# A change to a kernel

A Trainium2 kernel in raw Bass. Each change is traced through the code before it is run; then its result is given, and at the end why.

## The inputs

From the reference program:

~~~python
D_MODEL = 1024
BATCH = 1
SEQ = 256
DEPTH = 2
DEC_BATCH = 8
DEC_SEQ = 1
PAST_LEN = 256
PAGE_SIZE = 128
N_A_LAYERS = DEPTH // 2
N_B_LAYERS = DEPTH - N_A_LAYERS
N_DENSE = (DEPTH + 1) // 2
N_MOE = DEPTH // 2
GLA_HEADS = 4
GLA_KEY_DIM = D_MODEL // 2
GLA_VAL_DIM = D_MODEL
GLA_DK = GLA_KEY_DIM // GLA_HEADS
GLA_DV = GLA_VAL_DIM // GLA_HEADS
GLA_GATE_RANK = 16
GLA_GATE_NORM = 16.0
GLA_CHUNK = 64
GLA_IN_DIM = 2 * GLA_KEY_DIM + 2 * GLA_VAL_DIM + GLA_GATE_RANK
SB_HEADS = 16
SB_HEAD_DIM = D_MODEL // SB_HEADS
SB_QBLOCK = 128
SB_BIAS_INIT = -7.0
D_FF = 2816
N_EXPERTS = 8
TOP_K = 2
D_FF_EXPERT = 3584
EPS = 1e-6
kernel_name = "yoco_gla_stickbreaking_adaln_decoder_step"
~~~

The reference program's inputs, by name, type and shape:

~~~text
x_prompt: float32 [1, 256, 1024]
x_sample: float32 [8, 1, 1024]
cache_k: float32 [20, 128, 16, 64]
cache_v: float32 [20, 128, 16, 64]
state_gla: float32 [1, 8, 4, 128, 256]
page_table: int32 [8, 2]
c_prompt: float32 [1, 1024]
c_sample: float32 [8, 1024]
ada_w: float32 [2, 1024, 6144]
ada_b: float32 [2, 6144]
norm_mix: float32 [2, 1024]
norm_ffn: float32 [2, 1024]
gla_w_in: float32 [1, 1024, 3088]
gla_w_gate2: float32 [1, 16, 512]
gla_b_gate: float32 [1, 512]
gla_norm: float32 [1, 256]
gla_w_out: float32 [1, 1024, 1024]
kv_norm: float32 [1024]
kv_ada_w: float32 [1024, 2048]
kv_ada_b: float32 [2048]
kv_w: float32 [1024, 2048]
sb_w_q: float32 [1, 1024, 1024]
sb_b: float32 [1, 16]
sb_w_out: float32 [1, 1024, 1024]
ffn_w_gate_up: float32 [1, 1024, 5632]
ffn_w_down: float32 [1, 2816, 1024]
moe_w_router: float32 [1, 1024, 8]
moe_b_router: float32 [1, 8]
moe_w_gate_up: float32 [1, 8, 1024, 7168]
moe_w_down: float32 [1, 8, 3584, 1024]
final_norm: float32 [1024]
final_ada_w: float32 [1024, 2048]
final_ada_b: float32 [2048]
~~~

## The kernel

This version passes the check below. Parts that the changes do not touch are left out, as marked.

~~~python
from contextlib import ExitStack
import concourse.bass as bass
from concourse import mybir
ALU = mybir.AluOpType
ACT = mybir.ActivationFunctionType
AX = mybir.AxisListType
F32 = mybir.dt.float32
F32R = mybir.dt.float32r
U32 = mybir.dt.uint32
I32 = mybir.dt.int32
P = 128
D = 1024
KC = D // P
TP = 256
NB = 8
T = TP + NB
TT = 3
TOK = [P, P, NB]
NC9 = 1 + NB
STRIP = 32
STRIPS = P // STRIP
GH, DK, DV, C = 4, 128, 256, 64
# ... lines 23 to 25 left out
SH, SD = 16, 64
PAGES = 2
FF, FE, NE = 2816, 3584, 8
FFC, FEC = FF // P, FE // P
DOWN_ROWS = -(-FFC // KC)
# ... lines 31 to 34 left out
RING = 3
UNITS = 4
QUART = 1024
# ... lines 38 to 46 stand in the diff
IN_OF = {MIX0: IN_GLA, FFN0: IN_FFN, MIX1: IN_Q, KV: IN_KV}
SHORT, SHORT_IN = list(IN_OF), list(IN_OF.values())
LONG_NO = {MIX0: 0, FFN1: 1, FINAL: 2}
ROOT_NO = {MIX0: 0, FFN0: 1, MIX1: 2, FFN1: 3, FINAL: 4}
SHIFT = {MIX0: 0, FFN0: 24, KV: 96, MIX1: 48, FFN1: 72, FINAL: 112}
SCALE = {MIX0: 8, FFN0: 32, KV: 104, MIX1: 56, FFN1: 80, FINAL: 120}
GAIN = {MIX0: 0, FFN0: 16, KV: 32, MIX1: 8, FFN1: 24, FINAL: 40}
GATE = {MIX0: 16, FFN0: 40, MIX1: 64, FFN1: 88}
# ... lines 55 to 61 left out
ADA_BANKS = [[banks for start, banks in ADA_GROUPS if start <= i][-1][i % 2] for i in range(len(ADA_ORDER))]
# ... lines 63 to 73 left out
SLOT_AT, BEFORE = [], []
for tile in STREAM:
    SLOT_AT.append(SLOT_AT[TILE_AT[STAYS[tile]]] if tile in STAYS else (SLOT_AT[-1] + 1) % RING if SLOT_AT else 0)
    BEFORE.append(max((n for n, s in enumerate(SLOT_AT[:-1]) if s == SLOT_AT[-1]), default=None))
# ... lines 78 to 91 stand in the diff
UNIT_AT = {t: 4 * n for n, t in enumerate(SPLIT)}
# ... lines 93 to 108 left out
def build(nc, A, O, cap=CAP):
    y_prompt, y_sample, k_prompt, v_prompt, gla_prompt, k_sample, v_sample, gla_sample = O
    ctx = ExitStack()
    with ctx:
        def sb(name, shape, dt=F32):
            return ctx.enter_context(nc.sbuf_tensor(name, shape, dt))
        def sem(name):
            return ctx.enter_context(nc.semaphore(name))
# ... lines 117 to 119 left out
        stage = ExitStack()
# ... lines 121 to 123 left out
        stage = ExitStack()
        e_ring = [stage.enter_context(nc.sbuf_tensor(f"e_ring{i}", [P, TILE], F32)) for i in range(2)]
# ... lines 126 to 139 left out
        ident = sb("ident", [P, P])
        ones = sb("ones", [P, P])
        neg_after = sb("neg_after", [P, P])
        before = sb("before", [P, P])
# ... lines 144 to 152 left out
        psum = ctx.enter_context(nc.psum_tensor("psum", [P, 8 * 512], F32))
        pb = [psum[:, i * 512:(i + 1) * 512] for i in range(8)]
        stages = ctx.enter_context(ExitStack())
        def st_sb(stage, name, shape, dt=F32):
            return stage.enter_context(nc.sbuf_tensor(name, shape, dt))
        hh = st_sb(stages, "hh", [P, KC, T], F32R)
        hl = st_sb(stages, "hl", [P, KC, T], F32R)
        stage = ExitStack()
# ... lines 161 to 163 left out
        def piece(at, shape, work=work):
# ... lines 165 to 173 left out
        crow, at = piece(0, [NC9, D])
        csilu, at = piece(at, [NC9, D])
        at = 0
        la, at = piece(at, [P, GH, T])
# ... lines 178 to 182 left out
        cum, at = piece(at, [P, 32, HALF])
        qd, at = piece(at, [P, 32, HALF])
        kd, at = piece(at, [P, 32, HALF])
        qo, at = piece(at, [P, 16, HALF])
        ko, at = piece(at, [P, 16, HALF])
        qe, at = piece(at, [P, GH, TP])
        dec, at = piece(at, [P, 16])
# ... lines 190 to 192 left out
        rT, at = piece(at, [GR, T])
        ktok, at = piece(at, [P, 2, GH * DK])
        st, at = piece(at, [P, 8, C])
# ... lines 196 to 199 left out
        k_rows, at = piece(at, [P, NB, DK])
        restart, _ = piece(at, [P, TP])
        rows_kv, at = piece(at, [P, 3 * P])
        ss_o, at = piece(at, [P, 2 * GH + 1])
# ... lines 204 to 211 left out
        stage = ExitStack()
# ... lines 213 to 217 left out
        stage = ExitStack()
        kvq = st_sb(stage, "kvq", [P, 24, T])
        work3 = st_sb(stage, "work3", [P, WORK3])
        kvtok, at = piece(0, [P, TT, 2 * D], work3)
        q_row, at = piece(at, [P, D], work3)
        q_rows = [h[:].rearrange("p k t -> p (k t)")[:, i * D:(i + 1) * D] for i in range(2)] + [q_row]
        p_buf, at = piece(at, [P, 2, 2, 384], work3)
        l_buf, at = piece(at, [P, 2, 2, 384], work3)
        zs, at = piece(at, [P, PAGES, NB, STRIP], work3)
        ls, at = piece(at, [P, PAGES, NB, SH], work3)
        own_v, at = piece(at, [P, 8, SD], work3)
        qs_tok, at = piece(at, [NB, D], work3)
        own, at = piece(at, [P, 8], work3)
        sel_own, at = piece(at, [P, STRIPS], work3)
# ... lines 232 to 244 left out
        stage = ExitStack()
# ... lines 246 to 267 left out
        e_ring += [st_sb(stage, "e_ring2", [P, TILE])] + [ring[slot] for slot in OLD_SLOTS]
        gathered = ExitStack()
        x_tok = st_sb(gathered, "x_tok", [P, 2, D])
# ... lines 271 to 280 stand in the diff
        square_sum = st_sb(gathered, "square_sum", [P, 2])
        squares_s = st_sb(gathered, "squares_s", [P, NB])
        gathered.close()
        last_kept = y_g[0:KC, 0:3 * P]
        back = [ring[0][:, t * 2 * D:(t + 1) * 2 * D].rearrange("p (c d) -> p c d", c=2) for t in range(2)]
# ... lines 286 to 292 stand in the diff
        stage.close()
        def sel(b):
            return ident[0:NB, b:b + 1].to_broadcast([NB, P])
        S = {}
# ... lines 297 to 318 left out
              "tile_used", "xe_turned", "xe_act_kept", "xe_dve_kept", "gate_up_kept", "e_silu", "turned",
# ... lines 320 to 343 left out
        lands, count = [], [0] * RING
# ... lines 345 to 347 left out
        e_loaded = new_loaded + [loaded[slot] for slot in OLD_SLOTS]
        E_LAND0 = [16 * 2, 16 * TT, 1] + [count[slot] for slot in OLD_SLOTS]
# ... lines 350 to 357 left out
        def quarter(raw, kind, j, ks=4):
# ... lines 359 to 363 left out
        def unit(v, kind, n, ks=4):
# ... lines 365 to 382 left out
        def landed(eng, kind, i):
# ... lines 384 to 394 stand in the diff
        def rows(w, lo, n, c0=0, c1=D):
            return w[lo:lo + n * P, c0:c1].rearrange("(k p) c -> p k c", p=P)
        @block.sync
        def _(eng):
# ... lines 399 to 401 left out
            for n, (kind, i) in enumerate(STREAM):
                dst, landing = ring[SLOT_AT[n]], loaded[SLOT_AT[n]]
# ... lines 404 to 409 left out
                if kind in ("k_cache", "v_cache"):
                    cache = A["cache_k" if kind == "k_cache" else "cache_v"].rearrange("n s h d -> n s (h d)")
                    for j in range(4):
                        b, page = 2 * i + j // 2, j % 2
                        eng.dma_start(dst[:, j * D:(j + 1) * D], cache[pages[b, page]]).then_inc(landing, 16)
                    continue
                c = i * 512
                if kind == "ada":
# ... lines 418 to 420 left out
                    eng.dma_start(cols8(dst), rows(w, 0, KC, c, c + 512)).then_inc(landing, 16)
# ... lines 422 to 426 left out
                elif kind == "ffn_down":
                    half, r = i // DOWN_ROWS, i % DOWN_ROWS
                    k = chunks_of(kind, i)
                    eng.dma_start(cols8(dst)[:, 0:k, :], rows(A["ffn_w_down"][0], r * D, k, half * 512,
                                                              half * 512 + 512)).then_inc(landing, 16)
                else:
                    w = {"gla_in": A["gla_w_in"][0], "gla_out": A["gla_w_out"][0], "kv": A["kv_w"],
                         "sb_q": A["sb_w_q"][0], "sb_out": A["sb_w_out"][0]}[kind]
# ... lines 435 to 454 stand in the diff
                if j >= E_RING - RING:
# ... lines 456 to 470 stand in the diff
            eng.memset(ones[:], 1.0).then_inc(S["consts"], 1)
            eng.memset(ident[:], 0.0).then_inc(S["consts"], 1)
            eng.memset(neg_ones[:], -1.0).then_inc(S["consts"], 1)
            eng.wait_ge(S["consts"], 3)
            eng.affine_select(out=ident[:], in_=ident[:], compare_op=ALU.not_equal, fill=1.0, base=0,
# ... lines 476 to 512 left out
            src = A["state_gla"][0].rearrange("b h k v -> b k h v")
            dst = gla_sample[0].rearrange("b h k v -> b k h v")
# ... lines 515 to 533 left out
            for g in range(STRIPS):
                lo, at0 = g * STRIP, g % 2 * 2 + g // 2
# ... lines 536 to 568 left out
            def expert_rows(e):
                eng.indirect_dma_start(xe_rows[:], None, h_rows,
# ... lines 571 to 579 stand in the diff
            eng.wait_ge(S["most_ready"], 1)
            busiest = eng.value_load(most[0:1, 0:1], min_val=0, max_val=T)
            with eng.If(busiest <= cap):
# ... lines 583 to 585 left out
                eng.wait_ge(S["rows_placed"], 5)
                eng.wait_ge(S["xe_turned"], 2)
                expert_rows(1)
                eng.nop().then_inc(S["y_kept_free"], 1)
                for e in range(NE):
# ... lines 591 to 593 left out
                    eng.wait_ge(S["y_e_kept"], e + 1)
                    send_outputs(expert_out[e * CAP:(e + 1) * CAP, :], y_e)
                    eng.wait_ge(S["y_g_kept"], e + 1)
                    send_outputs(expert_gated[e * CAP:(e + 1) * CAP, :], y_g)
                    eng.wait_ge(S["y_e_sent"], 64 * (e + 1))
                    if e < NE - 1:
                        eng.nop().then_inc(S["y_kept_free"], 1)
                eng.wait_ge(S["tile_used"], NE * PER_E)
# ... lines 602 to 616 left out
        def _(eng):
# ... lines 618 to 702 left out
            def free_bank(n):
                if n >= 4:
                    who, value = empt[n - 4]
# ... lines 706 to 919 left out
            def later_sums(g):
# ... lines 921 to 925 left out
                for a in range(2):
                    last = eng.matmul(pb[2 * (g % 2) + a][:, 256:384], neg_ones[:], lg[:, a, P:2 * P], start=False, stop=True,
                                      skip_group_check=True)
                last.then_inc(S["rc_done"], 1)
            def values(g):
# ... lines 931 to 933 left out
                to = [pb[4][a * SD:(a + 1) * SD, 0:TP] for a in range(2)]
# ... lines 935 to 1021 left out
            for t in range(TT):
                n = TOK[t]
                to = pb[5][0:n, t * NE:(t + 1) * NE]
# ... lines 1025 to 1037 left out
            eng.wait_ge(S["rows_placed"], 1)
# ... lines 1039 to 1041 left out
            for lo, hi, value in ((1, 4, 3), (4, NE, 4)):
                eng.wait_ge(S["rows_placed"], value)
# ... lines 1044 to 1049 left out
            with eng.If(busiest <= cap):
                eng.wait_ge(S["last_gains"], 1)
                for n, row in enumerate((mod[:, GATE[FFN1]:GATE[FFN1] + KC, 0], gain[:, FINAL, :, 0],
                                         mod[:, SHIFT[FINAL]:SHIFT[FINAL] + KC, 0])):
                    last = eng.transpose(pb[2][0:KC, n * P:(n + 1) * P], row, ident[:])
                last.then_inc(S["once_turned"], 1)
# ... lines 1056 to 1130 stand in the diff
                    t, a = i // 2, i % 2
                    for j in range(4):
                        last = eng.transpose(pb[i][:, j * P:(j + 1) * P], x[:, 4 * a + j, t * P:(t + 1) * P], ident[:])
# ... lines 1134 to 1147 left out
            with eng.Else():
                eng.wait_ge(S["expert_rows"], 16)
                eng.wait_ge(S["down_kept"], 1)
                for t in range(TT):
                    n = TOK[t]
                    last = eng.transpose(pb[4][0:NE, t * P:t * P + n], gate_tok[0:n, t, :], ident[0:n, 0:n])
                last.then_inc(S["gateT_done"], 1)
                eng.wait_ge(S["gateT_kept"], 1)
                for e in range(NE):
# ... lines 1157 to 1194 stand in the diff
                    if i == 0:
# ... lines 1196 to 1203 left out
        def _(eng):
# ... lines 1205 to 1209 left out
            def split(m, late=False):
# ... lines 1211 to 1213 left out
                ks = chunks_of(kind, i)
# ... lines 1215 to 1468 left out
            eng.copy(lg8[:], pb[4][0:NE, 0:T]).then_inc(S["lg_kept"], 1)
            def keep_h_tok(i):
                t, a = i // 2, i % 2
                eng.wait_ge(S["h_tok_turned"], i + 1)
                eng.copy(h_tok[0:TOK[t], t, a * 512:(a + 1) * 512], pb[6 + i % 2][0:TOK[t], :]).then_inc(S["h_tok_kept"], 1)
# ... lines 1474 to 1486 left out
            eng.preload_act_table_set("silu_and_others")
            eng.wait_ge(S["most_ready"], 1)
            busiest = eng.value_load(most[0:1, 0:1], min_val=0, max_val=T)
# ... lines 1490 to 1520 stand in the diff
                    eng.copy(x_tok[:, i // 2, i % 2 * 512:(i % 2 + 1) * 512], pb[i]).then_inc(S["once_kept"], 1)
# ... lines 1522 to 1536 left out
                link(eng.copy(y_e[0:NB, :], psum[0:NB, 5 * 512:7 * 512]))
                eng.dma_start(y_sample.rearrange("b s d -> (b s) d"), y_e[0:NB, :]).then_inc(S["y_stored"], 16)
            with eng.Else():
                eng.wait_ge(S["gateT_done"], 1)
                eng.copy(gateT[:], pb[4][0:NE, 0:T]).then_inc(S["gateT_kept"], 1)
# ... lines 1542 to 1551 stand in the diff
                    t, a = i // 2, i % 2
                    eng.wait_ge(S["y_turned"], i + 1)
                    eng.copy(ytok[0:TOK[t], t, a * 512:(a + 1) * 512], pb[4 + i % 2][0:TOK[t], :]).then_inc(S["y_kept"], 1)
        @block.vector
        def _(eng):
# ... lines 1557 to 1561 left out
            def split(m, late=False):
# ... lines 1563 to 1565 left out
                ks = chunks_of(kind, i)
# ... lines 1567 to 1569 left out
                eng.tensor_tensor(unit(w_lo, kind, m, ks), quarter(slot(kind, i), kind, m % 4, ks),
                                  unit(w_hi, kind, m, ks), ALU.subtract).then_inc(S["lo_ready"], 1)
# ... lines 1572 to 1578 left out
            def ada_add(i):
                o = ADA_ORDER[i]
                eng.wait_ge(S["ada_turned"], i + 1)
                to, got = mod[:, 4 * o:4 * o + 4, :], pb[ADA_BANKS[i]].rearrange("p (k g c) -> p k c g", k=4, c=STRIP)
# ... lines 1583 to 1604 left out
            def gain_half(a):
                ks = slice(4 * a, 4 * a + 4)
# ... lines 1607 to 1684 left out
            def add_to_x(got, k, gate, parted, value):
                xs, ts = x[:, k, TP:T], tmp8[:, k, :]
                eng.scalar_tensor_tensor(x[:, k, 0:TP], got[:, 0:TP], mod[:, gate + k, 0:1], x[:, k, 0:TP], ALU.mult, ALU.add)
                eng.tensor_tensor(ts, got[:, TP:T], mod[:, gate + k, 1:NC9], ALU.mult).then_inc(parted, 1)
                eng.wait_ge(parted, value)
                return eng.tensor_tensor(xs, xs, ts, ALU.add)
# ... lines 1691 to 1981 left out
            eng.tensor_copy(row_from[0:CAP, 0:1], pb[4][0:CAP, 0:1]).then_inc(S["rows_placed"], 1)
# ... lines 1983 to 1992 left out
            with eng.If(busiest <= cap):
# ... lines 1994 to 2004 left out
                link(eng.tensor_scalar(slot_sum[:], slot_sum[:], ELSEWHERE, None, ALU.add))
                eng.tensor_copy(row_back[:], slot_sum[:])
                eng.wait_ge(S["rows_found"], 2)
# ... lines 2008 to 2040 stand in the diff
                    link(eng.scalar_tensor_tensor(x_tok[:, t, :], back[t][:, 0, :], w1[:, t:t + 1], x_tok[:, t, :], ALU.mult, ALU.add))
# ... lines 2042 to 2063 left out
            with eng.Else():
                steps[0] = branched
                eng.tensor_tensor(gate_tok[:], hit[:], per_expert(w1[:, 0:TT]), ALU.mult)
# ... lines 2067 to 2093 stand in the diff
         (1, NB, GH, DK, DV)]
def kernel(**inputs):
# ... lines 2096 to 2105 left out
    outs = [nc.dram_tensor(f"out_{i}", s, F32, kind="ExternalOutput").ap() for i, s in enumerate(_OUTS)]
# ... lines 2107 to 2109 left out
~~~

## The check

Each version is built for the chip and then run in the instruction-level simulator with its race detector on. The run must end, and the outputs must be finite and agree with the reference within bounds. A version can fail by a data race, a semaphore race, a deadlock, NaN or inf, wrong values, a read of memory that it has not written, or a refusal by the build. The simulator fills memory that was never written with NaN and refuses most reads of bytes that still belong to an earlier tile.

## Change 1, to the kernel above

~~~diff
--- before.py
+++ after.py
@@ -38,9 +38,8 @@
 AHEAD = UNITS - 1
 CAP = 96
 ROUNDS = 3
-FULL, REST = 256, 128
+OUT = D // (ROUNDS + 1)
 E_RING = 6
-PAIR = 2
 TILE = 4096
 MIX0, FFN0, MIX1, KV, FFN1, FINAL = range(6)
 IN_GLA, IN_GLA_OUT, IN_FFN, IN_Q, IN_KV, IN_SB_OUT = range(6)
@@ -78,14 +77,14 @@
 BASE = SLOT_AT[-1] + 1
 OLD_SLOTS = [(BASE + j) % RING for j in range(RING)]
 LAST_IN = [max(n for n, s in enumerate(SLOT_AT) if s == slot) for slot in OLD_SLOTS]
-PER_E = 21
-PER_BODY = PAIR * PER_E
-UP_TILES = 14
-GROUPS = ((0, 4, FULL), (4, 4, FULL), (8, 4, FULL), (12, 2, REST))
-GROUP_CHUNKS = (8, 8, 8, 4)
-CHUNK0 = (0, 8, 16, 24)
-TURN_AT = {4: 0, 8: 1, 12: 2, 14: 3}
-ROWS_TURN_AT = 18
+HALVES = ((0, 512), (2048, 384))
+HALF_TILES = 4
+UP_TILES = 4 * HALF_TILES
+DOWN_CHUNKS = (4, 4, 4, 4, 3, 3, 3, 3)
+PER_E = UP_TILES + len(DOWN_CHUNKS)
+CHUNKS = ((0, 8), (8, 8), (16, 12))
+TURN_AT = {9: 0, 11: 1, 17: 2}
+ROWS_TURN_AT = 21
 WORK = 13 * 1024 + 96
 WORK3 = WORK - 3 * P - SH
 SPLIT = [t for t in STREAM if t[0] not in ("k_cache", "v_cache", "ada")]
@@ -271,10 +270,12 @@
         row_bc = st_sb(gathered, "row_bc", [P, 3, D])
         xe_rows = st_sb(gathered, "xe_rows", [CAP, D])
         xe = st_sb(gathered, "xe", [P, KC, CAP])
-        picks = st_sb(gathered, "picks", [P, NE * TT, CAP], F32R)
+        routing = ExitStack()
+        picks = st_sb(routing, "picks", [P, NE * TT, CAP], F32R)
+        routing.close()
         at = st_sb(gathered, "at", [P, FEC, CAP])
-        silu_e = st_sb(gathered, "silu_e", [P, ROUNDS * FULL])
-        act_e = st_sb(gathered, "act_e", [P, ROUNDS * FULL])
+        silu_e = st_sb(gathered, "silu_e", [P, ROUNDS * 512])
+        act_e = st_sb(gathered, "act_e", [P, ROUNDS * 512])
         y_e = st_sb(gathered, "y_e", [P, D])
         y_g = st_sb(gathered, "y_g", [P, D])
         gate_s = st_sb(gathered, "gate_s", [NB, 2, NB])
@@ -286,7 +287,6 @@
         back.append(ring[1][:, 0:2 * D].rearrange("p (c d) -> p c d", c=2))
         gate_bc = st_sb(stage, "gate_bc", [P, NE, T])
         gateT = st_sb(stage, "gateT", [NE, T])
-        silu_m = st_sb(stage, "silu_m", [P, 2, T])
         gated = st_sb(stage, "gated", [P, 2, T])
         act_m = st_sb(stage, "act_m", [P, FEC, T])
         ytok = st_sb(stage, "ytok", [P, TT, D])
@@ -384,11 +384,9 @@
             n = TILE_AT[kind, i]
             eng.wait_ge(loaded[SLOT_AT[n]], lands[n])
         def expert_landed(eng, it, j):
-            n = j % E_RING
-            eng.wait_ge(e_loaded[n], it * (PER_BODY // E_RING * 16) + (E_LAND0[n] + 16 * (j // E_RING + 1)))
+            eng.wait_ge(e_loaded[j % E_RING], it * (PER_E // E_RING * 16) + (E_LAND0[j % E_RING] + 16 * (j // E_RING + 1)))
         def expert_cols(j, k, lo, n):
-            i = j % PER_E
-            width = 512 if i in (12, 13) else D
+            width = 4 * HALVES[j // (2 * HALF_TILES)][1] if j < UP_TILES else D
             return e_ring[j % E_RING][:, k * width + lo:k * width + lo + n]
         def cols8(tile, n=512):
             return tile[:, 0:KC * n].rearrange("p (k c) -> p k c", k=KC)
@@ -435,20 +433,20 @@
                     eng.dma_start(cols8(dst), rows(w, 0, KC, c, c + 512)).then_inc(landing, 16)
             up, down = A["moe_w_gate_up"][0], A["moe_w_down"][0]
             def load(j, it):
-                e, i = j // PER_E, j % PER_E
-                dst = e_ring[j % E_RING]
-                expert = it * PAIR + e
-                if i < 12:
-                    s, half = i % 4 // 2, i % 2
-                    c = s * FE + i // 4 * D
-                    src = up[expert, half * 512:(half + 1) * 512, c:c + D].rearrange("(k p) c -> p k c", p=P)
-                elif i < UP_TILES:
-                    c = (i - 12) * FE + 3 * D
-                    return cols8(dst), up[expert, :, c:c + 512].rearrange("(k p) c -> p k c", p=P)
+                expert, i = it + j // PER_E, j % PER_E
+                if i < UP_TILES:
+                    lo, width = HALVES[i // (2 * HALF_TILES)]
+                    s, k = i % (2 * HALF_TILES) // HALF_TILES, i % HALF_TILES * 2
+                    n = 2
+                    c = s * FE + lo
+                    src = up[expert, k * P:(k + n) * P, c:c + 4 * width]
                 else:
-                    lo = (i - UP_TILES) * 512
-                    src = down[expert, lo:lo + 512, :].rearrange("(k p) c -> p k c", p=P)
-                return dst[:].rearrange("p (k c) -> p k c", k=4), src
+                    n = DOWN_CHUNKS[i - UP_TILES]
+                    lo = sum(DOWN_CHUNKS[:i - UP_TILES]) * P
+                    width = OUT
+                    src = down[expert, lo:lo + n * P, :]
+                return (e_ring[j % E_RING][:, 0:n * 4 * width].rearrange("p (k c) -> p k c", k=n),
+                        src.rearrange("(k p) c -> p k c", p=P))
             eng.wait_ge(S["kv_stored"], 16 * 6)
             eng.wait_ge(S["unit_used"], NU)
             for j in range(E_RING):
@@ -456,15 +454,15 @@
                     eng.wait_ge(*read_out(*STREAM[LAST_IN[j - (E_RING - RING)]]))
                 to, src = load(j, 0)
                 eng.dma_start(to, src).then_inc(e_loaded[j], 16)
-            with eng.Fori(0, NE // PAIR - 1) as it:
-                for j in range(E_RING, PER_BODY + E_RING):
+            with eng.Fori(0, NE - 1) as it:
+                for j in range(E_RING, PER_E + E_RING):
                     to, src = load(j, it)
-                    value = eng.snap(it * PER_BODY + (j - E_RING + 1))
+                    value = eng.snap(it * PER_E + (j - E_RING + 1))
                     eng.wait_ge(S["tile_used"], value)
                     eng.dma_start(to, src).then_inc(e_loaded[j % E_RING], 16)
-            for j in range(E_RING, PER_BODY):
-                to, src = load(j, NE // PAIR - 1)
-                eng.wait_ge(S["tile_used"], (NE // PAIR - 1) * PER_BODY + (j - E_RING + 1))
+            for j in range(E_RING, PER_E):
+                to, src = load(j, NE - 1)
+                eng.wait_ge(S["tile_used"], (NE - 1) * PER_E + (j - E_RING + 1))
                 eng.dma_start(to, src).then_inc(e_loaded[j % E_RING], 16)
         @block.gpsimd
         def _(eng):
@@ -571,9 +569,9 @@
                                        bass.IndirectOffsetOnAxis(row_from[0:CAP, e:e + 1], 0)).then_inc(S["expert_rows"], 16)
             def send_outputs(to, of):
                 to = to[:, :]
-                strip = of[CAP:P, 0:ROUNDS * FULL].rearrange("p (r c) -> p r c", r=ROUNDS)
-                eng.dma_start(to[:, 0:ROUNDS * FULL], of[0:CAP, 0:ROUNDS * FULL]).then_inc(S["y_e_sent"], 16)
-                eng.dma_start(to[:, ROUNDS * FULL:D].rearrange("(r p) c -> p r c", p=STRIP), strip).then_inc(S["y_e_sent"], 16)
+                strip = of[CAP:P, 0:ROUNDS * OUT].rearrange("p (r c) -> p r c", r=ROUNDS)
+                eng.dma_start(to[:, 0:ROUNDS * OUT], of[0:CAP, 0:ROUNDS * OUT]).then_inc(S["y_e_sent"], 16)
+                eng.dma_start(to[:, ROUNDS * OUT:D].rearrange("(r p) c -> p r c", p=STRIP), strip).then_inc(S["y_e_sent"], 16)
             eng.wait_ge(S["h_rows_sent"], 16 * TT)
             eng.wait_ge(S["rows_placed"], 2)
             expert_rows(0)
@@ -1056,75 +1054,76 @@
                 def turn_rows():
                     for a in range(2):
                         for k in range(4):
-                            last = eng.transpose(pb[a][:, k * CAP:(k + 1) * CAP], xe_rows[:, (4 * a + k) * P:(4 * a + k + 1) * P],
+                            last = eng.transpose(pb[3 + a][:, k * CAP:(k + 1) * CAP], xe_rows[:, (4 * a + k) * P:(4 * a + k + 1) * P],
                                                  ident[0:CAP, 0:CAP])
                         last.then_inc(S["xe_turned"], 1)
-                def turn(g):
-                    bank0, width = 3 * (g % 2), GROUPS[g][2]
-                    for c in range(GROUP_CHUNKS[g]):
-                        r, lo = c * P // width, c * P % width
-                        to = pb[bank0 + c // 4][:, c % 4 * CAP:(c % 4 + 1) * CAP]
+                def turn(part):
+                    lo, n = CHUNKS[part]
+                    bank0 = 0 if part == 2 else 6
+                    base, width = HALVES[lo // 16]
+                    for c in range(lo, lo + n):
+                        r, at0 = divmod(c * P - base, width)
+                        to = pb[bank0 + (c - lo) // 4][:, (c - lo) % 4 * CAP:((c - lo) % 4 + 1) * CAP]
                         if r < ROUNDS:
-                            last = eng.transpose(to, act_e[0:CAP, r * width + lo:r * width + lo + P], ident[0:CAP, 0:CAP])
+                            last = eng.transpose(to, act_e[0:CAP, r * width + at0:r * width + at0 + P], ident[0:CAP, 0:CAP])
                             continue
                         for s in range(ROUNDS):
-                            last = eng.transpose(to[:, s * STRIP:(s + 1) * STRIP], act_e[CAP:P, s * width + lo:s * width + lo + P],
+                            last = eng.transpose(to[:, s * STRIP:(s + 1) * STRIP], act_e[CAP:P, s * width + at0:s * width + at0 + P],
                                                  ident[CAP:P, CAP:P])
                     last.then_inc(S["turned"], 1)
                 def rounds(outs, tokens, j, k, width, first, stop, opens=(0, 1, 2)):
                     for r in range(ROUNDS):
                         start = first and r in opens
                         w, rest = expert_cols(j, k, r * width, width), expert_cols(j, k, ROUNDS * width, width)
-                        eng.matmul(outs[r][0:64, :], tokens[:, 0:64], w, start=start, stop=stop, skip_group_check=True)
-                        eng.matmul(outs[r][64:CAP, :], tokens[:, 64:CAP], w, start=start, stop=stop, skip_group_check=True)
+                        for g in range(ROUNDS):
+                            strip = slice(g * STRIP, (g + 1) * STRIP)
+                            eng.matmul(outs[r][strip, :], tokens[:, strip], w, start=start, stop=stop, skip_group_check=True)
                         last = eng.matmul(outs[r][CAP:P, :], tokens[:, r * STRIP:(r + 1) * STRIP], rest, start=start, stop=stop,
                                           skip_group_check=True)
                     return last
-                down_outs = [psum[:, (6 * 512 + r * FULL):(6 * 512 + (r + 1) * FULL)] for r in range(ROUNDS)]
+                down_outs = [psum[:, 6 * 512 + r * OUT:6 * 512 + (r + 1) * OUT] for r in range(ROUNDS)]
                 eng.wait_ge(S["expert_rows"], 16)
                 turn_rows()
                 eng.wait_ge(S["once_kept"], 1)
-                with eng.Fori(0, NE // PAIR) as it:
-                    for e in range(PAIR):
-                        def of(per, n):
-                            return it * (PAIR * per) + (e * per + n)
-                        eng.wait_ge(S["xe_act_kept"], of(1, 1))
-                        eng.wait_ge(S["xe_dve_kept"], of(1, 1))
-                        for i in range(PER_E):
-                            j = e * PER_E + i
-                            if i < UP_TILES:
-                                g = min(i // 4, 3)
-                                first, n_tiles, width = GROUPS[g]
-                                if i == first and g == 1:
-                                    eng.wait_ge(S["rows_placed"], 5)
-                                if i == first and g >= 2:
-                                    eng.wait_ge(S["at_act_kept"], of(4, g - 1))
-                                    eng.wait_ge(S["at_dve_kept"], of(3, g - 1))
-                                expert_landed(eng, it, j)
-                                s = (i - first) * 2 // n_tiles
-                                outs = [pb[3 * (g % 2) + r][:, s * FULL:s * FULL + width] for r in range(ROUNDS)]
-                                ks = range(KC) if n_tiles == 2 else range((i - first) % 2 * 4, (i - first) % 2 * 4 + 4)
-                                for n, k in enumerate(ks):
-                                    last = rounds(outs, xe[:, k, :], j, n, width, k == 0, k == KC - 1)
-                            else:
-                                i0 = i - UP_TILES
-                                if i0 == 0:
-                                    eng.wait_ge(S["y_kept_free"], of(1, 1))
-                                    eng.wait_ge(S["at_act_kept"], of(4, 3))
-                                    eng.wait_ge(S["at_dve_kept"], of(3, 3))
-                                if i0 == 6:
-                                    eng.wait_ge(S["at_act_kept"], of(4, 4))
-                                expert_landed(eng, it, j)
-                                for k in range(4):
-                                    c = 4 * i0 + k
-                                    last = rounds(down_outs, at[:, c, :], j, k, FULL, c == 0, c == FEC - 1, opens=(0, 2))
-                            last.then_inc(S["tile_used"], 1)
-                            if i in TURN_AT:
-                                eng.wait_ge(S["gate_up_kept"], of(4, TURN_AT[i] + 1))
-                                turn(TURN_AT[i])
-                            if i == ROWS_TURN_AT:
-                                eng.wait_ge(S["expert_rows"], it * (PAIR * 16) + (e * 16 + 32))
-                                turn_rows()
+                eng.wait_ge(S["rows_placed"], 5)
+                for e in range(NE):
+                    eng.wait_ge(S["xe_act_kept"], e + 1)
+                    eng.wait_ge(S["xe_dve_kept"], e + 1)
+                    for j in range(PER_E):
+                        if j < UP_TILES:
+                            half, s, tile = j // (2 * HALF_TILES), j % (2 * HALF_TILES) // HALF_TILES, j % HALF_TILES
+                            if tile == 0 and s == 0 and e + half >= 1:
+                                eng.wait_ge(S["e_silu"], 2 * e + half)
+                            if tile == 0 and s == 1 and e + half >= 1:
+                                eng.wait_ge(S["gate_up_kept"], 2 * e + half)
+                            expert_landed(eng, e, j)
+                            width = HALVES[half][1]
+                            outs = [pb[3 * s + r][:, 0:width] for r in range(ROUNDS)]
+                            for n in range(2):
+                                k = 2 * tile + n
+                                last = rounds(outs, xe[:, k, :], j, n, width, k == 0, k == KC - 1)
+                        else:
+                            i = j - UP_TILES
+                            if i in (0, 4):
+                                eng.wait_ge(S["at_act_kept"], 3 * e + 2 + i // 4)
+                                eng.wait_ge(S["at_dve_kept"], 3 * e + 2 + i // 4)
+                            expert_landed(eng, e, j)
+                            for k in range(DOWN_CHUNKS[i]):
+                                c = sum(DOWN_CHUNKS[:i]) + k
+                                last = rounds(down_outs, at[:, c, :], j, k, OUT, c == 0, c == FEC - 1, opens=(0, 2))
+                        last.then_inc(S["tile_used"], 1)
+                        if j in TURN_AT:
+                            part = TURN_AT[j]
+                            eng.wait_ge(S["gate_up_kept"], 2 * e + 1 + part // 2)
+                            if part == 0 and e >= 1:
+                                eng.wait_ge(S["y_e_kept"], e)
+                            if part == 1:
+                                eng.wait_ge(S["at_act_kept"], 3 * e + 1)
+                                eng.wait_ge(S["at_dve_kept"], 3 * e + 1)
+                            turn(part)
+                        if j == ROWS_TURN_AT:
+                            eng.wait_ge(S["expert_rows"], 16 * (e + 2))
+                            turn_rows()
                 eng.wait_ge(S["xe_act_kept"], NE + 1)
                 eng.wait_ge(S["xe_dve_kept"], NE + 1)
                 for i in range(4):
@@ -1157,38 +1156,34 @@
                     if e >= 2:
                         eng.wait_ge(S["gbc_kept"], e - 1)
                     eng.matmul(pb[6 + e % 2][:, 0:T], sel(e), gateT[:], start=True, stop=True).then_inc(S["gbc_done"], 1)
-                with eng.Fori(0, NE // PAIR) as it:
-                    for e in range(PAIR):
-                        def of(per, n):
-                            return it * (PAIR * per) + (e * per + n)
-                        for n in range(FEC):
-                            g = n // 8
-                            first, n_tiles, width = GROUPS[g]
-                            if n % 8 == 0:
-                                for i in range(first, first + n_tiles):
-                                    expert_landed(eng, it, e * PER_E + i)
+                with eng.Fori(0, NE) as it:
+                    for part in range(4):
+                        half, s = part // 2, part % 2
+                        tiles = range(part * HALF_TILES, (part + 1) * HALF_TILES)
+                        for j in tiles:
+                            expert_landed(eng, it, j)
+                        lo, n_chunks = ((0, 16), (16, 12))[half]
+                        for n in range(lo, lo + n_chunks):
                             if n >= 2:
-                                eng.wait_ge(S["pair_kept"], of(FEC, n - 1))
+                                eng.wait_ge(S["pair_kept" if s else "pair_silu"], it * FEC + (n - 1))
                             else:
-                                eng.wait_ge(S["down_kept"], of(56, 1))
-                            for s in range(2):
-                                for k in range(KC):
-                                    i = first + s * n_tiles // 2 + (k // 4 if n_tiles == 4 else 0)
-                                    w = expert_cols(e * PER_E + i, k % 4 if n_tiles == 4 else k, n % 8 * P, P)
-                                    last = eng.matmul(pb[2 * (n % 2) + s][:, 0:T], w, h[:, k, :], start=k == 0, stop=k == KC - 1)
-                                last.then_inc(S["gate_half_done" if s == 0 else "pair_done"], 1)
-                        eng.wait_ge(S["pair_kept"], of(FEC, FEC))
-                        for i in range(7):
-                            j = e * PER_E + UP_TILES + i
-                            expert_landed(eng, it, j)
-                            for dc in range(8):
-                                n = 8 * i + dc
-                                if n >= 4:
-                                    eng.wait_ge(S["down_kept"], of(56, n - 2))
-                                for k in range(4):
-                                    last = eng.matmul(pb[n % 4][:, 0:T], expert_cols(j, k, dc * P, P), act_m[:, 4 * i + k, :],
-                                                      start=k == 0, stop=k == 3)
-                                last.then_inc(S["down_done"], 1)
+                                eng.wait_ge(S["down_kept"], it * 64 + 1)
+                            for k in range(KC):
+                                last = eng.matmul(pb[2 * s + n % 2][:, 0:T], expert_cols(tiles[k // 2], k % 2, (n - lo) * P, P),
+                                                  h[:, k, :], start=k == 0, stop=k == KC - 1)
+                            last.then_inc(S["pair_done" if s else "gate_half_done"], 1)
+                    eng.wait_ge(S["pair_kept"], it * FEC + FEC)
+                    for i in range(8):
+                        j, c0 = UP_TILES + i, sum(DOWN_CHUNKS[:i])
+                        expert_landed(eng, it, j)
+                        for dc in range(8):
+                            n = 8 * i + dc
+                            if n >= 4:
+                                eng.wait_ge(S["down_kept"], it * 64 + (n - 2))
+                            for k in range(DOWN_CHUNKS[i]):
+                                last = eng.matmul(pb[n % 4][:, 0:T], expert_cols(j, k, dc * P, P), act_m[:, c0 + k, :],
+                                                  start=k == 0, stop=k == DOWN_CHUNKS[i] - 1)
+                            last.then_inc(S["down_done"], 1)
                 sum_squares(FINAL)
                 for i in range(2 * TT):
                     t, a = i // 2, i % 2
@@ -1490,31 +1485,33 @@
             with eng.If(busiest <= cap):
                 def keep_rows(count):
                     eng.wait_ge(S["xe_turned"], count)
-                    eng.copy(xe[:, 0:4, :], pb[0][:, 0:4 * CAP].rearrange("p (k c) -> p k c", k=4)).then_inc(S["xe_act_kept"], 1)
+                    eng.copy(xe[:, 0:4, :], pb[3][:, 0:4 * CAP].rearrange("p (k c) -> p k c", k=4)).then_inc(S["xe_act_kept"], 1)
                 eng.wait_ge(S["once_turned"], 1)
                 eng.copy(last_kept, pb[2][0:KC, 0:3 * P]).then_inc(S["once_kept"], 1)
                 eng.wait_ge(S["once_kept"], 1)
                 eng.dma_start(last_rows.rearrange("n (k p) -> k n p", p=P),
                               last_kept.rearrange("k (n p) -> k n p", n=3)).then_inc(S["last_sent"], 16)
                 keep_rows(1)
-                with eng.Fori(0, NE // PAIR) as it:
-                    for e in range(PAIR):
-                        def of(per, n):
-                            return it * (PAIR * per) + (e * per + n)
-                        for g, (first, n_tiles, width) in enumerate(GROUPS):
-                            eng.wait_ge(S["tile_used"], of(PER_E, first + n_tiles))
-                            if g >= 1:
-                                eng.wait_ge(S["gate_up_kept"], of(4, g))
-                            gates = psum[:, 3 * (g % 2) * 512:3 * (g % 2 + 1) * 512].rearrange("p (r c) -> p r c", r=ROUNDS)
-                            eng.activation(silu_e[:, 0:ROUNDS * width].rearrange("p (r c) -> p r c", r=ROUNDS), gates[:, :, 0:width],
-                                           ACT.Silu).then_inc(S["e_silu"], 1)
-                            eng.wait_ge(S["turned"], of(4, g + 1))
-                            eng.copy(at[:, CHUNK0[g]:CHUNK0[g] + 4, :], pb[3 * (g % 2)][:, 0:4 * CAP]
-                                     .rearrange("p (k c) -> p k c", k=4)).then_inc(S["at_act_kept"], 1)
-                        keep_rows(of(2, 3))
-                        eng.wait_ge(S["tile_used"], of(PER_E, PER_E))
-                        eng.wait_ge(S["y_kept_free"], of(1, 1))
-                        eng.copy(y_e[:, 0:ROUNDS * FULL], psum[:, 6 * 512:6 * 512 + ROUNDS * FULL]).then_inc(S["y_e_kept"], 1)
+                def keep_turned(bank, lo):
+                    return eng.copy(at[:, lo:lo + 4, :], pb[bank][:, 0:4 * CAP].rearrange("p (k c) -> p k c", k=4))
+                with eng.Fori(0, NE) as it:
+                    for half in range(2):
+                        width = HALVES[half][1]
+                        eng.wait_ge(S["tile_used"], it * PER_E + (half * 2 + 1) * HALF_TILES)
+                        if half == 1:
+                            eng.wait_ge(S["gate_up_kept"], it * 2 + 1)
+                        eng.activation(silu_e[:, 0:ROUNDS * width].rearrange("p (r c) -> p r c", r=ROUNDS),
+                                       psum[:, 0:ROUNDS * 512].rearrange("p (r c) -> p r c", r=ROUNDS)[:, :, 0:width],
+                                       ACT.Silu).then_inc(S["e_silu"], 1)
+                        for part in ((0, 1), (2,))[half]:
+                            eng.wait_ge(S["turned"], it * 3 + (part + 1))
+                            if part == 2:
+                                keep_turned(2, 24)
+                            keep_turned((6, 6, 0)[part], CHUNKS[part][0]).then_inc(S["at_act_kept"], 1)
+                    keep_rows(it * 2 + 3)
+                    eng.wait_ge(S["tile_used"], it * PER_E + PER_E)
+                    eng.wait_ge(S["y_kept_free"], it + 1)
+                    eng.copy(y_e[:, 0:ROUNDS * OUT], psum[:, 6 * 512:6 * 512 + ROUNDS * OUT]).then_inc(S["y_e_kept"], 1)
                 eng.preload_act_table_set("sqrt_and_others")
                 for i in range(4):
                     eng.wait_ge(S["once_turned"], i + 2)
@@ -1542,10 +1539,14 @@
                 for e in range(NE):
                     eng.wait_ge(S["gbc_done"], e + 1)
                     eng.copy(gate_bc[:, e, :], pb[6 + e % 2][:, 0:T]).then_inc(S["gbc_kept"], 1)
-                with eng.Fori(0, NE // PAIR) as it:
-                    for n in range(PAIR * FEC):
-                        eng.wait_ge(S["gate_half_done"], it * (PAIR * FEC) + (n + 1))
-                        eng.activation(silu_m[:, n % 2, :], pb[2 * (n % 2)][:, 0:T], ACT.Silu).then_inc(S["pair_silu"], 1)
+                with eng.Fori(0, NE) as it:
+                    for n in range(FEC):
+                        if n == 0:
+                            eng.wait_ge(S["down_kept"], it * 64 + 1)
+                        eng.wait_ge(S["gate_half_done"], it * FEC + (n + 1))
+                        eng.activation(act_m[:, n, :], pb[n % 2][:, 0:T], ACT.Silu).then_inc(S["pair_silu"], 1)
+                        if n in (15, FEC - 1):
+                            eng.nop().then_inc(S["tile_used"], HALF_TILES)
                 eng.wait_ge(S["experts_done"], 1)
                 norm(FINAL, splits=False)
                 for i in range(6):
@@ -2008,33 +2009,32 @@
                 eng.tensor_copy(row_from[0:CAP, 1:NE], pb[3][0:CAP, 2:2 * NE].rearrange("p (e n) -> p e n", n=2)[:, :, 0]).then_inc(S["rows_placed"], 1)
                 def keep_rows(count):
                     eng.wait_ge(S["xe_turned"], count)
-                    eng.tensor_copy(xe[:, 4:KC, :], pb[1][:, 0:4 * CAP].rearrange("p (k c) -> p k c", k=4)).then_inc(S["xe_dve_kept"], 1)
+                    eng.tensor_copy(xe[:, 4:KC, :], pb[4][:, 0:4 * CAP].rearrange("p (k c) -> p k c", k=4)).then_inc(S["xe_dve_kept"], 1)
                 def gate_rows():
-                    most_cols = ROUNDS * FULL
+                    most_cols = ROUNDS * OUT
                     eng.tensor_tensor(y_g[0:CAP, 0:most_cols], y_e[0:CAP, 0:most_cols], row_bc[0:CAP, 0, 0:most_cols], ALU.mult)
                     strip = [v[CAP:P, 0:most_cols].rearrange("p (r c) -> p r c", r=ROUNDS) for v in (y_g, y_e)]
                     return eng.tensor_tensor(strip[0], strip[1], row_bc[CAP:P, 0, most_cols:D].unsqueeze(1)
-                                             .to_broadcast([STRIP, ROUNDS, FULL]), ALU.mult)
+                                             .to_broadcast([STRIP, ROUNDS, OUT]), ALU.mult)
                 keep_rows(2)
                 eng.wait_ge(S["last_spread"], 48)
-                with eng.Fori(0, NE // PAIR) as it:
-                    for e in range(PAIR):
-                        def of(per, n):
-                            return it * (PAIR * per) + (e * per + n)
-                        for g, (first, n_tiles, width) in enumerate(GROUPS):
-                            eng.wait_ge(S["tile_used"], of(PER_E, first + n_tiles))
-                            eng.wait_ge(S["e_silu"], of(4, g + 1))
-                            ups = psum[:, 3 * (g % 2) * 512:3 * (g % 2 + 1) * 512].rearrange("p (r c) -> p r c", r=ROUNDS)
-                            by_round = lambda v: v[:, 0:ROUNDS * width].rearrange("p (r c) -> p r c", r=ROUNDS)
-                            eng.tensor_tensor(by_round(act_e), by_round(silu_e), ups[:, :, FULL:FULL + width],
-                                              ALU.mult).then_inc(S["gate_up_kept"], 1)
-                            if GROUP_CHUNKS[g] > 4:
-                                eng.wait_ge(S["turned"], of(4, g + 1))
-                                eng.tensor_copy(at[:, CHUNK0[g] + 4:CHUNK0[g] + 8, :], pb[3 * (g % 2) + 1][:, 0:4 * CAP]
-                                                .rearrange("p (k c) -> p k c", k=4)).then_inc(S["at_dve_kept"], 1)
-                        keep_rows(of(2, 4))
-                        eng.wait_ge(S["y_e_kept"], of(1, 1))
-                        gate_rows().then_inc(S["y_g_kept"], 1)
+                with eng.Fori(0, NE) as it:
+                    for half in range(2):
+                        width = HALVES[half][1]
+                        by_round = lambda v: v[:, 0:ROUNDS * width].rearrange("p (r c) -> p r c", r=ROUNDS)
+                        eng.wait_ge(S["tile_used"], it * PER_E + (half + 1) * 2 * HALF_TILES)
+                        eng.wait_ge(S["e_silu"], it * 2 + (half + 1))
+                        eng.tensor_tensor(by_round(act_e), by_round(silu_e),
+                                          psum[:, 3 * 512:6 * 512].rearrange("p (r c) -> p r c", r=ROUNDS)[:, :, 0:width],
+                                          ALU.mult).then_inc(S["gate_up_kept"], 1)
+                        for part in ((0, 1), (2,))[half]:
+                            eng.wait_ge(S["turned"], it * 3 + (part + 1))
+                            lo = CHUNKS[part][0] + 4
+                            eng.tensor_copy(at[:, lo:lo + 4, :], pb[(7, 7, 1)[part]][:, 0:4 * CAP]
+                                            .rearrange("p (k c) -> p k c", k=4)).then_inc(S["at_dve_kept"], 1)
+                    keep_rows(it * 2 + 4)
+                    eng.wait_ge(S["y_e_kept"], it + 1)
+                    gate_rows().then_inc(S["y_g_kept"], 1)
                 for t in range(2):
                     eng.wait_ge(S[f"y_back{t}"], 32)
                     eng.wait_ge(S["once_kept"], 5)
@@ -2067,27 +2067,24 @@
                 link(eng.tensor_tensor(slot_of_hit[:, 0, :, :], hit2[:], per_expert(w2[:, 0:TT]), ALU.mult))
                 eng.tensor_tensor(gate_tok[:], gate_tok[:], slot_of_hit[:, 0, :, :], ALU.add).then_inc(S["down_kept"], 1)
                 eng.wait_ge(S["gbc_kept"], NE)
-                with eng.Fori(0, NE // PAIR) as it:
-                    for e in range(PAIR):
-                        def of(per, n):
-                            return it * (PAIR * per) + (e * per + n)
-                        for n in range(FEC):
-                            eng.wait_ge(S["pair_done"], of(FEC, n + 1))
-                            eng.tensor_tensor(gated[:, n % 2, :], pb[2 * (n % 2) + 1][:, 0:T], gate_bc[:, it * PAIR + e, :],
-                                              ALU.mult).then_inc(S["gated_ready"], 1)
-                            eng.wait_ge(S["gated_ready"], of(FEC, n + 1))
-                            eng.wait_ge(S["pair_silu"], of(FEC, n + 1))
-                            eng.tensor_tensor(act_m[:, n, :], silu_m[:, n % 2, :], gated[:, n % 2, :],
-                                              ALU.mult).then_inc(S["pair_kept"], 1)
-                            if n % 8 == 7 or n == FEC - 1:
-                                eng.nop().then_inc(S["tile_used"], GROUPS[n // 8][1])
-                        for n in range(56):
-                            eng.wait_ge(S["down_done"], of(56, n + 1))
-                            eng.wait_ge(S["down_kept"], of(56, n + 1))
-                            add_to_x(pb[n % 4], n % 8, GATE[FFN1], S["down_part"], of(56, n + 1)).then_inc(S["down_kept"], 1)
-                            if n % 8 == 7:
-                                eng.nop().then_inc(S["tile_used"], 1)
-                eng.wait_ge(S["down_kept"], NE * 56 + 1)
+                with eng.Fori(0, NE) as it:
+                    for n in range(FEC):
+                        eng.wait_ge(S["pair_done"], it * FEC + (n + 1))
+                        eng.tensor_tensor(gated[:, n % 2, :], pb[2 + n % 2][:, 0:T], gate_bc[:, it, :],
+                                          ALU.mult).then_inc(S["gated_ready"], 1)
+                        eng.wait_ge(S["gated_ready"], it * FEC + (n + 1))
+                        eng.wait_ge(S["pair_silu"], it * FEC + (n + 1))
+                        eng.tensor_tensor(act_m[:, n, :], act_m[:, n, :], gated[:, n % 2, :],
+                                          ALU.mult).then_inc(S["pair_kept"], 1)
+                        if n in (15, FEC - 1):
+                            eng.nop().then_inc(S["tile_used"], HALF_TILES)
+                    for n in range(64):
+                        eng.wait_ge(S["down_done"], it * 64 + (n + 1))
+                        eng.wait_ge(S["down_kept"], it * 64 + (n + 1))
+                        add_to_x(pb[n % 4], n % 8, GATE[FFN1], S["down_part"], it * 64 + (n + 1)).then_inc(S["down_kept"], 1)
+                        if n % 8 == 7:
+                            eng.nop().then_inc(S["tile_used"], 1)
+                eng.wait_ge(S["down_kept"], NE * 64 + 1)
                 eng.nop().then_inc(S["experts_done"], 1)
                 norm(FINAL)
 _OUTS = [(1, TP, D), (NB, 1, D), (1, TP, SH, SD), (1, TP, SH, SD), (1, 1, GH, DK, DV), (NB, 1, SH, SD), (NB, 1, SH, SD),
~~~

### Trace

1. The hunks, in order.
 - Constants: `OUT` = 1024 // 4 = 256. `HALVES` replaces `GROUPS`. `PER_E` = 16 + 8 = 24. `TURN_AT` is {9: 0, 11: 1, 17: 2} and `ROWS_TURN_AT` is 21.
 - SBUF: `picks` moves to a closed stack `routing`, `silu_e` and `act_e` grow from 768 to 1536 columns, and `silu_m` goes.
 - `expert_landed`, `expert_cols`: one expert per trip.
 - sync: `load` and its loops over `e_ring` and `tile_used`.
 - gpsimd: `send_outputs` uses `OUT`.
 - tensor, If: `turn_rows` moves from `pb[0]`, `pb[1]` to `pb[3]`, `pb[4]`. `turn` uses banks 6, 7, then 0 to 2. The expert loop is unrolled, and the `rows_placed` wait moves.
 - tensor, Else: four parts, banks 0 to 3.
 - scalar and vector: matching copies, counts and `tile_used` nops.

2. Loads. Up tiles hold 2 × 2048 = 4096 columns in half 0 and 2 × 1536 = 3072 in half 1. Down tiles hold 4 × 1024 or 3 × 1024. All fit `TILE` = 4096. Chunks are 4·4 + 4·3 = 28 = `FEC`. In the loop j runs 6 to 29, so for `it` = 6 the last loads are expert 7, tiles 0 to 5; the tail then loads j = 6 to 23 of expert 7. `PER_E // E_RING * 16` = 64 per trip, and 24 / 6 is whole, so slots repeat. The counts close.

3. SBUF. `picks` is 24·96·4 = 9216 bytes; it now shares bytes with what follows, where `at` alone is 10752. Growth of `silu_e` and `act_e` is 6144 bytes, less than the 9216 released. Can `at` overwrite `picks` in use? `at` is first written after `turned`, which the tensor queue raises after its routing matmuls, and matmuls complete in order. Other readers of `picks`, if any, are in omitted lines.

4. Chunk arithmetic in `turn`. Part 1, c = 12: divmod(1536, 512) = (3, 0), so the strip branch reads `act_e[CAP:P, s*512 ...]`. Part 2, c = 16: 2048 − 2048 = 0, r = 0; c = 25: 1152 / 384 = 3, the strip branch. Banks for part 2 are 0, 1, 2, four chunks each. Scalar keeps bank 2 (24 to 27) and bank 0 (16 to 19), vector keeps bank 1 (20 to 23). This closes.

5. Steady state in the If branch, e = 1. Gate half 0 writes banks 0 to 2 after `e_silu` >= 2. The part-2 copies out of these banks were awaited in e = 0 by `at_act_kept` >= 3 and `at_dve_kept` >= 3 at i = 4. Up half 0 writes banks 3 to 5 after `gate_up_kept` >= 2 and after `xe_act_kept`, `xe_dve_kept` >= 2, which cover the row copies from banks 3 and 4. Turn 0 at j = 9 writes banks 6 and 7 after `y_e_kept` >= 1. Turn 1 waits for `at_act_kept` and `at_dve_kept` >= 4. Down at i = 0 waits for 5. `turn_rows` at j = 21 follows `gate_up_kept` >= 4 at j = 17, so the ups of half 1 have been read.

6. Does `act_e` half 1 overwrite half 0 too early? Vector waits for `turned` >= 3·it + 2 before its half-1 multiply, so no. `silu_e` half 1 waits for `gate_up_kept` >= 2·it + 1, and the next half 0 comes after `turned` >= 3·it + 3, which follows the second multiply.

7. Down PSUM. Rounds 0 and 1 share bank 6; `opens=(0, 2)` starts only round 0 there, on each of the four quadrants. The Trainium skill's PSUM page gives the zero region as bank × quadrants written, so round 1 finds clear bits and overwrites. Strips at 0, 32, 64 and 96 are legal column tiles.

8. The first trip, before the loop. The new code is `eng.wait_ge(S["expert_rows"], 16)`, `turn_rows()`, `eng.wait_ge(S["once_kept"], 1)`, `eng.wait_ge(S["rows_placed"], 5)`. `turn_rows` now writes `pb[3 + a][:, k * CAP:(k + 1) * CAP]`, so columns 0 to 383 of banks 3 and 4. Who last uses bank 3? Vector does: `eng.tensor_copy(row_from[0:CAP, 1:NE], pb[3][0:CAP, 2:2 * NE]...)`, which increments `rows_placed`. Column 0 of `row_from` comes earlier, from `pb[4]`.

9. Which count is the `pb[3]` copy? gpsimd issues `expert_rows(0)`, which reads `row_from[0:CAP, 0:1]`, after `rows_placed` >= 2, and `expert_rows(1)`, which reads column 1, after `rows_placed` >= 5. The tensor engine waits for 3 and 4 for experts 1 to 7. So the `pb[4]` copy is count 2 and the `pb[3]` copy is count 5.

10. Is that copy ordered before the new write? The write waits for `expert_rows` >= 16, which is the gather for expert 0. That gather needs `h_rows_sent` and `rows_placed` >= 2, not 5. `most_ready` precedes the branch, while the copy stands inside vector's If, behind `rows_found` >= 2. `last_gains` guards the `pb[2]` transposes; its increment is in an omitted line. Everything vector does after the copy is printed through the expert loop and holds no increment of `last_gains`, so vector does not raise it behind the copy. `rows_placed` >= 5 is awaited only after the transposes are issued.

11. Before the change `turn_rows` wrote banks 0 and 1, and the wait for 5 stood at g == 1, ahead of the first use of banks 3 to 5. Now bank 3 is written ahead of the wait. The transposes touch `pb[3][:, 0:384]`, which includes columns 2 to 15 on partitions 0 to 95 that vector reads. The PSUM page calls a TensorE write with a VectorE read on one bank × quadrant a collision; here the bytes overlap too.

12. Could `keep_rows(2)` on vector help? It follows the copy on vector, so it orders vector's own later read of `pb[4]`, but it does not hold the tensor write. Bank 4 closes: its copy is count 2, carried through the gather.

13. Else branch. Down counts become 64 per expert, and `n - 2` frees bank n % 4. `tile_used` gets 4 + 4 + 4 + 4 + 8 = 24. Scalar's nop at n = 27 and vector's nop at n = 15 are not ordered with each other, since part 2 waits only for `pair_silu`; the loader's wait for 5 to 8 can then be met by either. That is a possible semaphore race, in the branch taken only when an expert has more than 96 tokens.

14. Ranking. The `pb[3]` write against vector's `row_from` copy is met first in the If branch, before any expert matmul, and no printed wait orders it. The Else suspicion depends on the branch. Forecast: a data race on PSUM bank 3, between the first `turn_rows` and the `rows_placed` copy.

Verdict before the run: it fails with a data race (chance of passing: 8 in 100).

### Result

The version failed with a data race.

~~~text
PsumBankConflict: PSUM bank conflict (core 0): PE WRITE(psum) and the earlier DVE READ(psum) both use PSUM bank 3, partitions 0-31, and nothing orders them: the earlier instruction is DVE instruction #612 and engine PE is only synchronized with DVE instructions through #605.
Prior Instruction I-15963 : DVE TensorCopy wait:S[rows_found]>=2 out=[dt.uint32@row_from_set+1:[[8, 96], [1, 7]]] in=[dt.float32@psum_set+1538:[[4096, 96], [2, 7]]]  update:S[rows_placed]++1
Current Instruction I-5815 :  PE Matmult wait:S[expert_rows]>=16 out=[dt.float32@psum_set+1536:[[4096, 128], [1, 96]]] in=[dt.float32@ident_set:[[128, 96], [1, 96]], dt.float32@xe_rows_set:[[1024, 96], [1, 128]]] start_tensor_calc=True stop_tensor_calc=True is_transpose=True tile_size=(128, 128) tile_position=(0, 0) 
~~~

## Trying a fix

Steps 8 to 11 found this fault. DVE instruction #612 is the `row_from` copy of `pb[3]` awaiting `rows_found` >= 2, while PE is synchronized with DVE only through #605. The first `turn_rows` must follow `rows_placed` >= 5.

~~~diff
--- before.py
+++ after.py
@@ -1083,8 +1083,8 @@
                     return last
                 down_outs = [psum[:, 6 * 512 + r * OUT:6 * 512 + (r + 1) * OUT] for r in range(ROUNDS)]
+                eng.wait_ge(S["rows_placed"], 5)
                 eng.wait_ge(S["expert_rows"], 16)
                 turn_rows()
                 eng.wait_ge(S["once_kept"], 1)
-                eng.wait_ge(S["rows_placed"], 5)
                 for e in range(NE):
                     eng.wait_ge(S["xe_act_kept"], e + 1)
~~~

The fifth `rows_placed` increment is on the copy that reads `pb[3]`, so the wait now orders that read before the first transpose. No count changes. Vector makes the copy before `keep_rows(2)`, its first printed wait on `xe_turned`, so a deadlock is unlikely. The main remaining risk is the unordered `tile_used` nops of scalar and vector in the Else branch, which the first fault may have hidden. Chance of passing: 80 in 100.

The patched version passed the check.

The run confirms that awaiting `rows_placed` >= 5 ahead of the first `turn_rows()` removes the reported race; the patched version was not run on a chip. It cures the fault and keeps the new banks. It gives up the overlap of those transposes with vector's copy. The `tile_used` risk in the forecast remains in the code. The failed run was in the If branch, where the reported transpose stands, and nothing printed shows the Else branch being run, so the pass does not settle it.

## Why change 1 failed

The deciding rule, from the message and the Trainium skill's PSUM page: accesses by two engines to one bank and quadrant must be ordered. That page has a chip raise `PSUM_COLLISION` with mostly wrong reads; here the bytes overlap too. A run on a chip could go wrong if the two accesses met in time, or if the transposes wrote bank 3 before the copy read it (not run). Before the change, the wait at `g == 1` stood ahead of bank 3's first expert matmul.

The trace in hindsight. The forecast was right; step 10 decided it, by following `expert_rows` back to `rows_placed` >= 2.

Step 11, "columns 2 to 15", is false: the step of 2 reads 2, 4, up to 14, seven columns.

Step 13, "are not ordered with each other", is false for its pair. Part 2 first awaits tile 11, loaded after `tile_used` >= 6 in the first trip; scalar's first nop gives 4, so vector's n = 15 nop must come before scalar's n = 27 nop, and the loader's waits for 5 to 8 are met by vector's nop alone. What stays unordered is vector's last nop of an expert against scalar's next n = 15 nop. The patched version leaves those nops as they were.

Step 9 inferred counts 2 and 5 partly from waits; step 3 leaves other readers of `picks` open.

To carry over. When a change moves a write to another PSUM bank, find the last reads and writes of that bank and quadrant by other engines, and check that each is ordered before the new write, for example by a wait on its own increment or on that of a later compute instruction of its engine; an earlier count of the same semaphore, carried through a DMA, does not cover it.
